# A change to a kernel

A Trainium2 kernel in raw Bass for eight cores. Each change is traced through the code before it is run; then its result is given, and at the end why.

## The inputs

From the reference program:

~~~python
D_MODEL = 4096
BATCH = 4
SEQ = 2048
DEPTH = 1
MIX_WIDTH = D_MODEL
HEAD_DIM = 128
CONV_WIDTH = MIX_WIDTH // 2
GMLP_WIDTH = MIX_WIDTH - CONV_WIDTH
CONV_GROUPS = CONV_WIDTH // HEAD_DIM
GMLP_HEADS = GMLP_WIDTH // HEAD_DIM
CONV_K = 3
CHUNK = 128
D_FF = 4 * D_MODEL
IN_PROJ_WIDTH = 3 * CONV_WIDTH + 2 * GMLP_WIDTH
EPS = 1e-5
kernel_name = "hybrid_shortconv_gmlp_block"
def setup_inputs(seed: int = 0) -> dict:
    key = jax.random.key(seed)
    ks = jax.random.split(key, 13)
    f32 = jnp.float32
    x = jax.random.normal(ks[0], (BATCH, SEQ, D_MODEL), f32)
    mix_norm_g = 1.0 + 0.02 * jax.random.normal(ks[1], (DEPTH, D_MODEL), f32)
    w_in = jax.random.normal(ks[2], (DEPTH, D_MODEL, IN_PROJ_WIDTH), f32) * D_MODEL ** -0.5
    conv_w = jax.random.normal(ks[3], (DEPTH, CONV_K, CONV_WIDTH), f32) * CONV_K ** -0.5
    spatial_w = jax.random.normal(ks[4], (DEPTH, GMLP_HEADS, CHUNK, CHUNK), f32) * (0.5 * CHUNK ** -0.5)
    spatial_b = 1.0 + 0.02 * jax.random.normal(ks[5], (DEPTH, GMLP_HEADS, CHUNK), f32)
    conv_out_norm_g = 1.0 + 0.02 * jax.random.normal(ks[6], (DEPTH, CONV_WIDTH), f32)
    gmlp_out_norm_g = 1.0 + 0.02 * jax.random.normal(ks[7], (DEPTH, GMLP_WIDTH), f32)
    w_out = jax.random.normal(ks[8], (DEPTH, MIX_WIDTH, D_MODEL), f32) * MIX_WIDTH ** -0.5
    mlp_norm_g = 1.0 + 0.02 * jax.random.normal(ks[9], (DEPTH, D_MODEL), f32)
    w_up = jax.random.normal(ks[10], (DEPTH, D_MODEL, D_FF), f32) * D_MODEL ** -0.5
    w_down = jax.random.normal(ks[11], (DEPTH, D_FF, D_MODEL), f32) * D_FF ** -0.5
    final_norm_g = 1.0 + 0.02 * jax.random.normal(ks[12], (D_MODEL,), f32)
    return {"x": x, "mix_norm_g": mix_norm_g, "w_in": w_in, "conv_w": conv_w,
            "spatial_w": spatial_w, "spatial_b": spatial_b,
            "conv_out_norm_g": conv_out_norm_g, "gmlp_out_norm_g": gmlp_out_norm_g,
            "w_out": w_out, "mlp_norm_g": mlp_norm_g, "w_up": w_up, "w_down": w_down,
            "final_norm_g": final_norm_g}
~~~

## The kernel

This version passes the check below. Parts that the changes do not touch are left out, as marked.

~~~python
import numpy as np
from contextlib import ExitStack
import concourse.bass as bass
import concourse.mybir as mybir
from concourse.bass_utils import run_bass_kernel_spmd
F32 = mybir.dt.float32
BF16 = mybir.dt.bfloat16
AF = mybir.ActivationFunctionType
ALU = mybir.AluOpType
AXX = mybir.AxisListType.X
D = 4096
TOK = 1024
NT = 8
KC = 32
CW = 2048
DFF = 16384
EPS = 1e-5
NP = DFF // 256
KN = 6
NK = 10
NPP = NP - KN * NK
NPL = 2 * NPP
NPAR = 112
NWARM = 44
XTW = TOK + 2
NQ = 2 * NK
LASTQ = 2 * NQ - 1
KBX = [(0, 4), (4, 8), (8, 16), (16, 24), (24, 32)]
XS = [(0, 4), (4, 8), (8, 12), (12, 14)]
UP_FIRST = (5, 2, 6, 1, 3, 4, 7)
UP_ORDER = (1, 6, 7, 5, 2, 3, 4)
OPS = (3, 5, 4, 2, 1, 6, 7)
ORDER = (0, 1, 4, 5, 2, 3, 6, 7)
class Steps:
    def __init__(self, nc, es, known):
        self.nc, self.es, self.known = nc, es, known
        self.sems, self.count, self.seen = {}, {}, {}
    def sem(self, name):
        if name not in self.sems:
            self.sems[name] = self.es.enter_context(self.nc.semaphore(name))
            self.count[name] = 0
        return self.sems[name]
    def one(self, name, *key, by=1):
        s = self.sem(name)
        self.count[name] += by
        assert (name, key) not in self.seen, (name, key)
        self.seen[name, key] = self.count[name]
        return s, by
    def dma(self, name, *key):
        return self.one(name, *key, by=16)
    def at(self, name, *key):
        s = self.sem(name)
        return s, self.known[name, key] if self.known else 1
# ... lines 54 to 60 left out
    def spatial(hd):
        return [(("s", hd, h), ("dve_in", "bias", hd, h)) for h in range(2)]
# ... lines 63 to 91 left out
        for half in (1, 0):
# ... lines 93 to 106 left out
        for half in range(2):
# ... lines 108 to 111 left out
GROUPS = psum_groups()
BANK = {k: i % 8 for i, (k, _) in enumerate(GROUPS)}
BANK_FREE = {GROUPS[i][0]: GROUPS[i - 8][1] for i in range(8, len(GROUPS))}
def build(known):
    nc = bass.Bass("TRN2", target_bir_lowering=False)
    dt_in = lambda n, s: nc.dram_tensor(n, s, F32, kind="ExternalInput").ap()
# ... lines 118 to 130 left out
    w_d = dt_in("w_d", [NK * 16, 128, KN * 512])
    w_pl = dt_in("w_pl", [8, 128, NPL * 512])
    out = nc.dram_tensor("out", [TOK, D], F32, kind="ExternalOutput").ap()
    h_d = nc.dram_tensor("h_d", [8, 128, 4096], F32).ap()
    hh_d = nc.dram_tensor("hh_d", [4, 128, 4096], F32).ap()
    a7_d = [[nc.dram_tensor("a7_d%d_%d" % (k, h), [128, 7 * KN * 256], BF16).ap() for h in range(2)]
            for k in range(NK)]
    m_d = [[nc.dram_tensor("m_d%d_%d" % (i, j), [128, 2048], F32).ap() for j in range(4)] for i in range(2)]
    al_d = nc.dram_tensor("al_d", [NPL, 128, TOK], BF16).ap()
    with ExitStack() as es:
        sb = lambda n, s, d: es.enter_context(nc.sbuf_tensor(n, s, d))
        st = Steps(nc, es, known)
        one, dma, at = st.one, st.dma, st.at
        AB_BYTES = 65536 + KC * XTW * 2
        T_BYTES = 46 * 1024
        AB = sb("AB", [128, AB_BYTES // 4], F32)
        TT = sb("TT", [128, T_BYTES // 4], F32)
        WS = sb("ws", [128, 8192], F32)
# ... lines 149 to 152 left out
        ps = [es.enter_context(nc.psum_tensor("ps%d" % i, [128, 512], F32)) for i in range(8)]
        def view(t, lo, n, dt=F32):
            ap = t[:, lo // 4:(lo + n * (4 if dt == F32 else 2) + 3) // 4]
            return ap if dt == F32 else ap.bitcast(dt)[:, 0:n]
        slots = [view(WS, i * 8192, 4096, BF16) for i in range(4)] + \
                [view(TT, 16384 + i * 8192, 4096, BF16) for i in range(2)]
        yT = view(AB, 0, 32768, BF16).rearrange("p (c t) -> p c t", t=TOK)
        XT = view(AB, 65536, KC * XTW, BF16).rearrange("p (c t) -> p c t", t=XTW)
        X2 = view(AB, 65536, 32768, BF16).rearrange("p (c t) -> p c t", t=TOK)
# ... lines 162 to 199 left out
        a21 = view(TT, 13312, 512, BF16)
        ah = [view(t_, lo, 7 * KN * 256, BF16) for t_, lo in ((TT, 11264), (AB, 12288))]
        ah3 = [a.rearrange("p (o i t) -> p o i t", i=KN, t=256) for a in ah]
        AH_CUT = [slice(0, 4 * KN * 256), slice(4 * KN * 256, 7 * KN * 256)]
        W_AT = [[(AB, lo) for lo in (0, 6144, 33792, 39936, 46080, 52224, 58368)],
                [(TT, 32768), (TT, 38912)] + [(WS, 6144 * i) for i in range(5)]]
        wdb = [[view(t_, lo, KN * 512, BF16) for t_, lo in W_AT[s]] for s in range(2)]
        wop = [{3: w[0], 5: w[1], 2: w[2], 4: w[3], 1: w[4], 6: w[5], 7: w[6]} for w in wdb]
        AL_AT = [[(WS, 2048 * i) for i in range(NPL)],
                 [(AB, lo) for lo in (58368, 60416, 62464, 8192, 10240)] + [(TT, 45056), (WS, 30720), (TT, 8192)]]
        al = [[view(t_, lo, TOK, BF16) for t_, lo in p] for p in AL_AT]
        PL_AT = [[(TT, 24576), (TT, 16384), (WS, 16384), (WS, 24576)],
                 [(AB, lo) for lo in (0, 33792, 41984, 50176)]]
        wpl = [[view(t_, lo, NPL * 512, BF16) for t_, lo in p] for p in PL_AT]
        mg = view(TT, 0, 2048)
        mgt = [mg[:, i * 512:(i + 1) * 512] for i in range(4)]
        hs = view(TT, 8192, 512)
        junk2 = view(AB, 64512, 512, BF16)
        gf1 = [view(TT, 45056, 512), view(WS, 30720, 512)]
        hu = [view(TT, 0, 1024), view(TT, 4096, 1024)]
        gf2 = view(TT, 11264, 2048)
        HH_AT = [(TT, 19456), (AB, 12288), (AB, 20480), (WS, 0), (WS, 8192), (WS, 16384), (TT, 32768)]
        hh = [view(t_, lo, 2048).rearrange("p (b c) -> p b c", c=512) for t_, lo in HH_AT]
        g1 = pcol[:, 0:32]
        ga = pcol[:, 32:48]
        gb = pcol[:, 48:64]
# ... lines 226 to 241 left out
        def slot_of(i):
            if i >= UP0:
                p = (i - UP0) // 2
                return (p % 3 if p < NP - 4 else p % 2) * 2 + i % 2
            return i % 4
        half_cols = lambda h: slice(h * 512, (h + 1) * 512)
        pcs = lambda p: slice(p * 342, (p + 1) * 342)
        def blk(Q):
            return Q // 2 if Q < NQ else 2 * NK - 1 - Q // 2
        def at_acc(b, t):
            return acc[:, b, t, :]
        def turn_done(db):
            return [at("turn%d" % t, db) for t in range(NT)]
        def acc_of(dl, m, tp):
            return {3: (2 * dl + 1, tp), 5: (2 * dl + 1, tp), 4: (2 * dl, tp + 4), 2: (2 * dl, tp + 4),
                    1: (2 * dl + 1, tp + 4), 6: (2 * dl + 1, tp + 4), 7: (2 * dl, tp)}[m]
        def mend_tiles(j):
            g, odd = j // 2, j % 2
            dl, tp = g // 4, g % 4
            return dl, tp, [(0, tp + 4, 1), (1, tp + 4, 3)] if odd else [(1, tp, 2), (0, tp, 0)]
        FQ = [(b, t0) for dl in range(2) for half in range(2) for t0 in (2 * half, 2 * half + 4)
              for b in (2 * dl, 2 * dl + 1)]
        def sync_program(e):
            for k in range(4):
                e.dma_start(out=xst[k], in_=xT[k]).then_inc(*dma("x%d" % k, k))
                e.dma_start(out=fst[1][:, half_cols(k)], in_=w_kq[0][:, half_cols(k)]).then_inc(*dma("w0a%d" % k))
            e.dma_start(out=fst[0], in_=w_kq[0][:, 2048:4096]).then_inc(*dma("w0b"))
            for k in (4, 5):
                e.dma_start(out=xst[k], in_=xT[k]).then_inc(*dma("x%d" % k, k))
            def bias_load(hd):
                e.dma_start(out=biasb[hd % 2], in_=sp_b[hd].partition_broadcast(128)).then_inc(
                    *dma("bias%d" % (hd % 2), hd))
# ... lines 274 to 279 left out
            def x_load(db):
                e.dma_start(out=xr[db % 2], in_=x[:, db * 512:(db + 1) * 512].rearrange(
                    "(t p) c -> p t c", p=128)).then_inc(*dma("xr%d" % (db % 2), db))
                e.dma_start(out=g2b[db % 2], in_=g2r[db * 512:(db + 1) * 512].partition_broadcast(128)).then_inc(
                    *dma("g2b%d" % (db % 2), db))
            def turn(db, t):
                e.wait_ge(*at("dve_out", "x2", db, t))
                e.dma_start_transpose(out=X2[:, db * 4:db * 4 + 4, t * 128:(t + 1) * 128], in_=x2t[t]).then_inc(
                    *dma("turn%d" % t, db))
# ... lines 289 to 292 left out
            for db in range(8):
# ... lines 294 to 300 left out
                e.wait_ge(*at("dve_out", "o", db, 0, 7))
                e.dma_start(out=h_d[db].rearrange("p (t c) -> p t c", c=512), in_=xr[db % 2]).then_inc(
                    *dma("h_store%d" % (db % 2), db))
            def store_plain(p):
                quad = {11: A7[1], 22: A7[2], 12: A7[5], 21: A7[6]} if p % 2 else \
                    {11: A7[3], 22: A7[4], 12: a12, 21: a21}
                e.wait_ge(*at("act_up", "q11", p))
                for i, (n, c, h) in enumerate(((11, 0, 0), (21, 0, 1), (12, 1, 0), (22, 1, 1))):
                    if p > 0:
                        e.wait_ge(*at("al_st%d" % i, p - 1))
                    e.dma_start(out=al_d[2 * p + c][:, half_cols(h)], in_=quad[n]).then_inc(*dma("al_st%d" % i, p))
            def store_seven(p):
                k, i = divmod(p - NPP, KN)
                e.wait_ge(*at("dve_up", "a7", p, 7))
                for h in range(2):
                    src = at7_last if p == NP - 1 else at7
                    e.dma_start(out=a7_d[k][h].rearrange("p (o i t) -> p o i t", i=KN, t=256)[:, :, i, :],
                                in_=src[:, :, h * 256:(h + 1) * 256]).then_inc(
                        *dma("a7_last%d" % h if p == NP - 1 else "a7_st%d" % h, p))
            def half_load(h, k, n):
                for c in range(2):
                    if n > 0:
                        e.wait_ge(*at("pe_dn", "m", n, h, (2, 7)[c], 1))
                    e.dma_start(out=ah[h][:, AH_CUT[c]], in_=a7_d[k][h][:, AH_CUT[c]]).then_inc(
                        *dma("ah%d" % (2 * h + c), n))
            for p in range(NP):
                if p == NP - 2:
# ... lines 328 to 330 left out
                    e.dma_start(out=view(WS, 0, NPL * 1024, BF16).rearrange("p (c t) -> p c t", t=TOK),
                                in_=al_d.rearrange("c p t -> p c t")).then_inc(*dma("al", 0))
                if p < NPP:
                    store_plain(p)
# ... lines 335 to 340 left out
            store_seven(NP - 1)
            e.wait_ge(*at("pe_dn", "p22", 0, 3))
            half_load(0, 0, 0)
            for h in range(2):
                e.wait_ge(*at("a7_last%d" % h, NP - 1))
            def hh_load(i):
                t = ORDER[i]
                e.dma_start(out=hh[i % 7], in_=hh_d[:, :, t * 512:(t + 1) * 512].rearrange("b p c -> p b c")).then_inc(
                    *dma("hh%d" % (i % 7), i))
            for Q in range(1, LASTQ - 1, 2):
                if Q != NQ - 1:
                    for h in range(2):
                        half_load(h, blk(Q + 1), Q)
            e.wait_ge(*at("pe_dn", "m", LASTQ - 1, 1, 7, 1))
            e.wait_ge(*at("dve_dn", "mend_g", 15, 1))
            for c in range(NPL):
                e.dma_start(out=al[1][c], in_=al_d[c]).then_inc(*dma("al", 1 + c))
            e.wait_ge(*at("pe_dn", "m", LASTQ, 0, 7, 1))
            e.dma_start(out=gf2, in_=fin_g[2048:4096].partition_broadcast(128)).then_inc(*dma("gf2"))
            for i in range(2):
                e.wait_ge(*at("hh_st%d" % i, 15))
            hh_load(0)
            e.wait_ge(*at("pe_dn", "m", LASTQ, 1, 7, 1))
            for i in range(1, 7):
                hh_load(i)
            def store(t, c0, src):
                w = src.shape[1] * src.shape[2]
                first = (t, c0) == (ORDER[0], 0)
                e.dma_start(out=out[t * 128:(t + 1) * 128, c0:c0 + w].rearrange("p (b c) -> p b c", c=512),
                            in_=src).then_inc(*dma("out_first" if first else "out", t, c0))
# ... lines 371 to 391 left out
        def pool_program(e):
            def w_load(i):
                e.dma_start(out=slots[slot_of(i)], in_=order[i]).then_inc(*dma("slot%d" % slot_of(i), i))
            def first_x(k):
                if k >= 8:
                    e.wait_ge(*at("act_in", "x_sq", k - 8))
                e.dma_start(out=xst[k % 8], in_=xT[k]).then_inc(*dma("xp%d" % (k % 8), k))
            def first_half(i):
                e.dma_start(out=slots[1][:, i * 2048:(i + 1) * 2048], in_=w_kq[1][:, i * 2048:(i + 1) * 2048]).then_inc(
                    *dma("w1%s" % "vu"[i]))
# ... lines 402 to 443 left out
            def pair_load(p):
                for f in range(2):
                    i = UP0 + 2 * p + f
                    old = p - 3 if p < NP - 2 else p - 2
                    if old == 0:
                        e.wait_ge(*at("pe_up", "up", 0, 7))
                    elif old > 0:
                        e.wait_ge(*at("pe_up", "up", old, (3, 4)[f]))
                    w_load(i)
            e.wait_ge(*at("h_store1", 7))
            e.wait_ge(*at("act_out", "sq", 7, 7))
            e.wait_ge(*at("dve_out", "x2", 7, 7))
            for p in range(2, NP - 2):
                pair_load(p)
            def plain_load(n, b):
                e.dma_start(out=wpl[n][b], in_=w_pl[4 * n + b]).then_inc(*dma("wpl%d" % b, n))
            e.wait_ge(*at("pe_up", "up", NP - 5, 4))
            plain_load(0, 1)
            plain_load(0, 0)
            pair_load(NP - 2)
            pair_load(NP - 1)
            def wd_load(Q):
                n, k, dl = Q // NQ, blk(Q), Q % 2
                for j in (0, 2, 1, 3):
                    if Q >= 2:
                        e.wait_ge(*at("pe_dn", "m", Q - 2, 1, (3, 5, 2, 4)[j], 1))
                    elif Q == 1 and j >= 2:
                        e.wait_ge(*at("pe_dn", "p22", 1, 3))
                    e.dma_start(out=wdb[Q % 2][j], in_=w_d[k * 16 + (2 * n + dl) * 4 + j]).then_inc(
                        *dma("wd%d_%d" % (Q % 2, j), Q))
            e.wait_ge(*at("pe_up", "up", NP - 1, 6))
            wd_load(0)
            e.wait_ge(*at("pe_up", "up", NP - 1, 4))
            plain_load(0, 3)
            plain_load(0, 2)
            def untangle(dl, half):
                for tp in (2 * half, 2 * half + 1):
                    e.wait_ge(*at("dve_dn", "acc", LASTQ - 1 + dl, half, 7, tp % 2))
                    t12, t21, t11, t22 = at_acc(2 * dl + 1, tp), at_acc(2 * dl, tp + 4), at_acc(2 * dl, tp), \
                        at_acc(2 * dl + 1, tp + 4)
                    e.tensor_tensor(out=t11, in0=t11, in1=t12, op=ALU.subtract).then_inc(*one("pool_dn", 11, dl, tp))
                    e.tensor_tensor(out=t21, in0=t21, in1=t12, op=ALU.subtract).then_inc(*one("pool_dn", 21, dl, tp))
                    e.wait_ge(*at("pool_dn", 21, dl, tp))
                    e.tensor_tensor(out=t22, in0=t22, in1=t21, op=ALU.subtract).then_inc(*one("pool_dn", 22, dl, tp))
            for Q in range(LASTQ):
                if Q % 2 == 0 and Q not in (0, NQ):
                    e.wait_ge(*at("ah1", Q - 1))
                wd_load(Q + 1)
            untangle(0, 0)
            e.wait_ge(*at("pe_dn", "m", LASTQ - 1, 1, 7, 1))
            for b in range(4):
                plain_load(1, b)
            untangle(0, 1)
            untangle(1, 0)
            untangle(1, 1)
            e.wait_ge(*at("gf2"))
            for t in ORDER:
                e.wait_ge(*at("act_dn", "last", t, 1))
# ... lines 502 to 504 left out
        def act_program(e):
# ... lines 506 to 518 left out
            def root(dst, src, width, bias, *key):
                e.activation(out=dst, in_=src, func=AF.Sqrt, scale=1.0 / width, bias=bias).then_inc(*one(*key))
            def u_gelu(hd, p):
                g = gu[hd % 4][:, half_cols(p)]
                e.wait_ge(*at("dve_in", "u", hd, p))
                e.activation(out=g, in_=g, func=AF.Gelu_apprx_tanh).then_inc(*one("act_in", "u", hd, p))
            def v_gelu(n, t, src):
                e.activation(out=gv[:, t, :], in_=src, func=AF.Gelu_apprx_tanh, scale=inv8[:, t:t + 1]).then_inc(
                    *one("act_in", "v", n, t))
            def spatial(hd):
                for h in range(2):
                    e.wait_ge(*at("dve_in", "gate", hd, h))
                    if hd > 0:
                        e.wait_ge(*at("dve_in", "ysq", hd - 1, h))
                    e.activation(out=sq[h], in_=tb[h], func=AF.Square).then_inc(*one("act_in", "ysq", hd, h))
                    e.activation(out=yT[:, 16 + hd, half_cols(h)], in_=tb[h], func=AF.Copy,
                                 scale=gb[:, hd:hd + 1]).then_inc(*one("act_in", "y", hd, h))
# ... lines 536 to 584 left out
            def copy(src, dst, *key):
                e.activation(out=dst, in_=src, func=AF.Copy).then_inc(*one("act_up", *key))
            def relu(src, dst, *key):
                e.activation(out=dst, in_=src, func=AF.Relu).then_inc(*one("act_up", *key))
            def square(src, dst, *key):
                e.activation(out=dst, in_=src, func=AF.Square).then_inc(*one("act_up", *key))
            def quads(p):
                if p < NPP and p % 2:
                    return {11: A7[1], 22: A7[2], 12: A7[5], 21: A7[6]}
                a = A7_LAST if p == NP - 1 else A7
                return {11: a[3], 22: a[4], 12: a12, 21: a21}
# ... lines 596 to 607 left out
            for p in range(1, NP):
                A, B, C = [ps[BANK[n, p]][:] for n in "ABC"]
# ... lines 610 to 645 left out
            def spill(dl, half):
                for tp in (2 * half, 2 * half + 1):
                    e.wait_ge(*at("dve_dn", "acc", NQ - 2 + dl, half, 7, tp % 2))
                    e.dma_start(out=m_d[dl][tp].rearrange("p (b t c) -> p b t c", b=2, c=512),
                                in_=acc[:, 2 * dl:2 * dl + 2, tp:tp + 5:4, :]).then_inc(*dma("md%d" % (4 * dl + tp)))
            def hs_load(j, n):
                dl, tp, tiles = mend_tiles(j)
                b, t = 2 * dl + tiles[n][0], tiles[n][1]
                if n or j:
                    e.wait_ge(*at("dve_dn", "mend_h", *((j, 0) if n else (j - 1, 1))))
                e.dma_start(out=hs, in_=h_d[b][:, t * 512:(t + 1) * 512]).then_inc(*dma("hs", j, n))
            def mend_load(j):
                dl, tp, tiles = mend_tiles(j)
                if j % 8 == 0:
                    for b in (2 * dl, 2 * dl + 1):
                        if j:
                            e.wait_ge(*at("dve_dn", "mend_g", j - 1, 1))
                        e.dma_start(out=gf1[b % 2], in_=fin_g[b * 512:(b + 1) * 512].partition_broadcast(128)).then_inc(
                            *dma("gf1_%d" % (b % 2), j))
                if j % 2 == 0:
                    for n in range(2):
                        if j > 0:
                            e.wait_ge(*at("hh_st%d" % n, j - 1))
                    e.wait_ge(*at("md%d" % (4 * dl + tp)))
                    e.dma_start(out=mg, in_=m_d[dl][tp]).then_inc(*dma("mg", j))
                hs_load(j, 0)
            def mend(j):
                dl, tp, tiles = mend_tiles(j)
                for n, (bo, t, i) in enumerate(tiles):
# ... lines 675 to 680 left out
                    if n == 0:
                        hs_load(j, 1)
                    e.wait_ge(*at("dve_dn", "mend_g", j, n))
                    e.dma_start(out=hh_d[b][:, t * 512:(t + 1) * 512], in_=mgt[i]).then_inc(*dma("hh_st%d" % n, j))
            def h_load(i):
                b, t0 = FQ[i]
                if i >= 2:
                    e.wait_ge(*at("dve_dn", "fold", i - 2, 1))
                e.dma_start(out=hu[i % 2], in_=h_d[4 + b][:, t0 * 512:(t0 + 2) * 512]).then_inc(*dma("hu%d" % (i % 2), i))
            for Q in (NQ - 2, NQ - 1):
                spill(Q % 2, 0)
                spill(Q % 2, 1)
            mend_load(0)
            for j in range(16):
                mend(j)
                if j < 15:
                    mend_load(j + 1)
            for n in range(2):
                e.wait_ge(*at("hh_st%d" % n, 15))
            for i in range(10):
                h_load(i)
            def finish(t):
                i = ORDER.index(t)
                e.wait_ge(*at("dve_dn", "inv", t))
                e.wait_ge(*at("hh%d" % (i % 7), i))
                e.activation(out=hh[i % 7], in_=hh[i % 7], func=AF.Copy, scale=fin8[:, t:t + 1]).then_inc(
                    *one("act_dn", "x", t))
                e.wait_ge(*at("pool_dn", "g", t))
                v = acc[:, 0:2, t, :]
                e.activation(out=v, in_=v, func=AF.Copy, scale=fin8[:, t:t + 1]).then_inc(*one("act_dn", "low", t))
            junk_free = ("act_dn", "mend", 15, 1)
            for i, (t, b) in enumerate([(t, b) for t in ORDER for b in range(4)]):
                if i in (0, 1, 4, 5, 8, 9):
                    h_load(10 + 2 * (i // 4) + i % 4)
                e.wait_ge(*at("dve_dn", "last", t, b))
                e.wait_ge(*at(*junk_free))
                junk_free = ("act_dn", "last", t, b)
                e.activation(out=junk2, in_=at_acc(b, t), func=AF.Square,
                             accum_out=statp[:, t * 8 + 4 + b:t * 8 + 5 + b]).then_inc(*one("act_dn", "last", t, b))
                u = ORDER[i // 4 - 1]
                if b == 1 and i > 4:
                    e.wait_ge(*at("dve_dn", "sum", u))
                    root(fin8[:, u:u + 1], fin8[:, u:u + 1], D, EPS, "act_dn", "root", u)
                if b == 2 and i > 4:
                    finish(u)
            t = NT - 1
# ... lines 727 to 736 left out
        def dve_program(e):
            def add(dst, a, b, key, op=ALU.add):
                e.tensor_tensor(out=dst, in0=a, in1=b, op=op).then_inc(*one(*key))
# ... lines 740 to 776 left out
            def u_scale(hd, p, src):
                e.tensor_tensor(out=gu[hd % 4][:, half_cols(p)], in0=src, in1=inv_bc[:, 2 + p * 512:514 + p * 512],
                                op=ALU.mult).then_inc(*one("dve_in", "u", hd, p))
            def u_piece(hd, p):
                e.wait_ge(*at("pe_in", "u", hd, p))
                if p == 0:
                    e.wait_ge(*at("dve_in", "gate", hd - 4, 1))
                u_scale(hd, p, ps[BANK["u", hd, p]][:])
# ... lines 785 to 862 left out
            def x2_scale(db, t):
                if db > 0:
                    e.wait_ge(*at("turn%d" % t, db - 1))
                e.scalar_tensor_tensor(out=x2t[t], in0=xr[db % 2][:, t, :], scalar=guard[:, t:t + 1], in1=g2b[db % 2],
                                       op0=ALU.mult, op1=ALU.mult).then_inc(*one("dve_out", "x2", db, t))
            def x_sum(n, i0, i1):
                r = slice(i0, i1)
                o, a, b, op = {1: (S1, x11, x22, ALU.add), 6: (S6, x11, x12, ALU.add), 7: (S7, x21, x22, ALU.add),
                               3: (x12, x12, x22, ALU.subtract), 4: (x21, x21, x11, ALU.subtract)}[n]
                e.tensor_tensor(out=o[:, r], in0=a[:, r], in1=b[:, r], op=op).then_inc(*one("dve_up", "x", n, i0))
            def w_sum(p, n):
                f0, f1 = [slots[slot_of(UP0 + 2 * p + f)] for f in range(2)]
                b11, b12, b21, b22 = f0[:, 0:2048], f0[:, 2048:4096], f1[:, 0:2048], f1[:, 2048:4096]
                s1, s2, s5 = wsum[p % 2]
                o, a, b, op = {5: (s5, b11, b12, ALU.add), 2: (s2, b21, b22, ALU.add), 1: (s1, b11, b22, ALU.add),
                               6: (b21, b21, b11, ALU.subtract), 7: (b12, b12, b22, ALU.subtract)}[n]
                e.tensor_tensor(out=o, in0=a, in1=b, op=op).then_inc(*one("dve_up", "w", p, n))
            def w_here(p):
                for i in (UP0 + 2 * p, UP0 + 2 * p + 1):
                    e.wait_ge(*at("slot%d" % slot_of(i), i))
            LAST_X = [((6, 0), (6, 1)), ((6, 2), (6, 3)), ((7, 0), (7, 1)), ((7, 2),), (), (), (), ()]
# ... lines 884 to 953 left out
            def mlp_scale():
                e.reduce_sum(out=tmp8, in_=statp[:].rearrange("p (t b) -> p t b", b=8), axis=AXX).then_inc(
                    *one("dve_up", "scale", 0))
                e.wait_ge(*at("dve_up", "scale", 0))
                e.tensor_scalar(out=tmp8, in0=tmp8, scalar1=1.0 / D, scalar2=EPS, op0=ALU.mult, op1=ALU.add).then_inc(
                    *one("dve_up", "scale", 1))
                for i in range(2):
                    e.wait_ge(*at("dve_up", "scale", 1 + i))
                    add(tmp8, tmp8, guard, ("dve_up", "scale", 2 + i), ALU.mult)
                e.wait_ge(*at("dve_up", "scale", 3))
                e.reciprocal(out=inv2m, in_=tmp8).then_inc(*one("dve_up", "inv2m"))
            M = {n: ps[BANK["up", 0, n]][:] for n in UP_FIRST}
# ... lines 966 to 1004 left out
            def next_sum(p, n):
                if p + 1 < NP:
                    if n == 1:
                        w_here(p + 1)
                    if n in (1, 2, 5):
                        e.wait_ge(*at("pe_up", "up", p - 1, n))
                    w_sum(p + 1, n)
            for p in range(1, NP):
                A, B, C, E = [ps[BANK[n, p]][:] for n in "ABCE"]
# ... lines 1014 to 1039 left out
            def wd_sum(Q, n):
                o = wop[Q % 2]
                r, a, b, op = {6: (6, 2, 3, ALU.add), 3: (3, 3, 5, ALU.subtract), 1: (1, 2, 5, ALU.add),
                               7: (7, 4, 5, ALU.add), 4: (4, 4, 2, ALU.subtract)}[n]
                if n == 6:
                    for j in range(4):
                        e.wait_ge(*at("wd%d_%d" % (Q % 2, j), Q))
                    if Q >= 2:
                        e.wait_ge(*at("pe_dn", "m", Q - 2, 1, 7, 1))
                add(o[r], o[a], o[b], ("dve_dn", "w", Q, n), op)
            def evict(dst, src, *key):
                e.tensor_copy(out=dst, in_=src).then_inc(*one(*key))
            for dl in range(2):
                for tp in range(4):
                    pa, pb = ps[BANK["pa", dl, tp]][:], ps[BANK["pb", dl, tp]][:]
                    t12 = at_acc(2 * dl + 1, tp)
                    e.wait_ge(*at("pe_dn", "p12", dl, tp))
                    evict(t12, pa, "dve_dn", "p12", dl, tp)
                    e.wait_ge(*at("pe_dn", "p21", dl, tp))
                    e.wait_ge(*at("dve_dn", "p12", dl, tp))
                    add(at_acc(2 * dl, tp + 4), pb, t12, ("dve_dn", "p21", dl, tp))
                    e.wait_ge(*at("pe_dn", "p11", dl, tp))
                    evict(at_acc(2 * dl, tp), pa, "dve_dn", "p11", dl, tp)
                    e.wait_ge(*at("pe_dn", "p22", dl, tp))
                    evict(at_acc(2 * dl + 1, tp + 4), pb, "dve_dn", "p22", dl, tp)
                    if (dl, tp) == (0, 0):
                        sevens(NP - 1)
                    if dl == 1:
                        for m in ((6,), (3,), (1, 7), (4,))[tp]:
                            wd_sum(0, m)
            def h_add(v, t, c, *key):
                e.scalar_tensor_tensor(out=v, in0=v, scalar=inv2m[:, t:t + 1], in1=c, op0=ALU.mult,
                                       op1=ALU.add).then_inc(*one("dve_dn", *key))
            def mend_step(j, r):
                dl, tp, tiles = mend_tiles(j)
                subs = [(3, 1)] if j % 2 else [(0, 2), (1, 2)]
                if r in (1, 2) and r <= len(subs):
                    a, b = subs[r - 1]
                    if j % 2 == 0:
                        e.wait_ge(*at("mg", j))
                    add(mgt[a], mgt[a], mgt[b], ("dve_dn", "mend_s", j, r - 1), ALU.subtract)
                if r in (3, 10):
                    n = 0 if r == 3 else 1
                    bo, t, i = tiles[n]
                    e.wait_ge(*at("hs", j, n))
                    e.wait_ge(*at("dve_dn", "mend_s", j, len(subs) - 1))
                    h_add(mgt[i], t, hs, "mend_h", j, n)
                if r in (5, 12):
                    n = 0 if r == 5 else 1
                    bo, t, i = tiles[n]
                    e.wait_ge(*at("act_dn", "mend", j, n))
                    e.wait_ge(*at("gf1_%d" % bo, j // 8 * 8))
                    add(mgt[i], mgt[i], gf1[bo], ("dve_dn", "mend_g", j, n), ALU.mult)
            def fold(i, x):
                b, t0 = FQ[i]
                e.wait_ge(*at("pool_dn", 22, b // 2, t0 % 4 + x))
                if x == 0:
                    e.wait_ge(*at("hu%d" % (i % 2), i))
                h_add(at_acc(b, t0 + x), t0 + x, hu[i % 2][:, x * 512:(x + 1) * 512], "fold", i, x)
            unit = ("dve_dn", "p22", 1, 3)
            for Q in range(2 * NQ):
                dl = Q % 2
                sums = dict(zip((1, 4, 7, 9, 11) if dl else (5, 7, 9, 11, 13), (6, 3, 1, 7, 4)))
                for half in range(2):
                    folds = dict(zip((4, 5, 7, 8, 10, 11, 12, 13), [(4 * half + i, x) for i in range(4) for x in range(2)]))
                    e.wait_ge(*at(*unit))
                    unit = ("dve_dn", "acc", Q, half, 7, 1)
                    for r, (m, x) in enumerate([(m, x) for m in OPS for x in range(2)]):
                        tp = 2 * half + x
                        v = at_acc(*acc_of(dl, m, tp))
                        bank = ps[BANK["w" if m in (5, 2, 6) else "z", Q, half, x]][:]
                        e.wait_ge(*at("pe_dn", "m", Q, half, m, x))
                        if Q // 2 == NK and m == 3:
                            e.wait_ge(*at("md%d" % (4 * dl + tp)))
                        if m in (5, 2, 6):
                            e.wait_ge(*at("dve_dn", "acc", Q, half, {5: 3, 2: 4, 6: 1}[m], x))
                        if Q // 2 == NK and m in (3, 4, 1, 7):
                            evict(v, bank, "dve_dn", "acc", Q, half, m, x)
                        else:
                            add(v, bank, v, ("dve_dn", "acc", Q, half, m, x))
                        if half == 1 and Q < LASTQ and r in sums:
                            wd_sum(Q + 1, sums[r])
                        if half == 0 and 0 <= Q - NQ - 2 < 16:
                            mend_step(Q - NQ - 2, r)
                        if Q == LASTQ and r in folds:
                            fold(*folds[r])
            def inverse(t):
                e.wait_ge(*at("act_dn", "root", t))
                e.reciprocal(out=fin8[:, t:t + 1], in_=fin8[:, t:t + 1]).then_inc(*one("dve_dn", "inv", t))
            def both(t):
                v = acc[:, 2:4, t, :]
                e.wait_ge(*at("dve_dn", "inv", t))
                e.wait_ge(*at("gf2"))
                e.scalar_tensor_tensor(out=v, in0=v, scalar=fin8[:, t:t + 1],
                                       in1=gf2[:, 1024:2048].rearrange("p (b c) -> p b c", c=512), op0=ALU.mult,
                                       op1=ALU.mult).then_inc(*one("dve_dn", "both", t))
            for i, (t, b) in enumerate([(t, b) for t in ORDER for b in range(4)]):
                if i in (0, 1, 4, 5, 8, 9, 12, 13):
                    f = 8 + 2 * (i // 4) + i % 4
                    fold(f, 0)
                    fold(f, 1)
                v = at_acc(b, t)
                e.wait_ge(*at("pe_dn", "last", t, b))
                if b == 0:
                    e.wait_ge(*at("dve_dn", "fold", 7, 1))
                if b >= 2:
                    e.wait_ge(*at("dve_dn", "fold", 8 + i // 8 * 2 + b - 2, 1))
                e.scalar_tensor_tensor(out=v, in0=ps[BANK["last", t, b]][:], scalar=inv2m[:, t:t + 1], in1=v,
                                       op0=ALU.mult, op1=ALU.add).then_inc(*one("dve_dn", "last", t, b))
                if (t, b) == (NT - 1, 3):
                    e.wait_ge(*at("act_dn", "last", t, 2))
                    e.reduce_sum(out=tmp8[:, 0:1], in_=statp[:, t * 8:t * 8 + 7], axis=AXX).then_inc(
                        *one("dve_dn", "rest0"))
# ... lines 1153 to 1155 left out
                u = ORDER[i // 4 - 1]
                if b == 1 and i > 4:
                    e.wait_ge(*at("act_dn", "last", u, 3))
                    e.reduce_sum(out=fin8[:, u:u + 1], in_=statp[:, u * 8:u * 8 + 8], axis=AXX).then_inc(
                        *one("dve_dn", "sum", u))
                if b == 2 and i > 4:
                    inverse(u)
                    both(u)
# ... lines 1164 to 1170 left out
        def pe_program(e):
            def begin(*key):
                if key in BANK_FREE:
                    e.wait_ge(*at(*BANK_FREE[key]))
                return ps[BANK[key]]
# ... lines 1176 to 1179 left out
            def run(bank, pairs, name, *key, first=True, last=True, again=False):
                for i, (l, r) in enumerate(pairs):
                    mm = e.matmul(bank, lhsT=l, rhs=r, start=first and i == 0, stop=last and i == len(pairs) - 1,
                                  skip_group_check=again)
                mm.then_inc(*one(name, *key))
            def slot_here(i):
                e.wait_ge(*at("slot%d" % slot_of(i), i))
                return slots[slot_of(i)]
            for q, (k0, k1) in enumerate(KBX):
# ... lines 1189 to 1212 left out
                for i in range(8):
                    hd, p = i // 2, i % 2
                    run(begin("u0", q, i)[:], [(sl[:, off + k * 512 + hd * 128:off + k * 512 + hd * 128 + 128],
                                                XT[:, k0 + k, 2 + p * 512:514 + p * 512]) for k in range(n)],
                        "pe_in", "u0", q, i)
            def in_piece(slot, lo, n, name, *key):
                run(begin(*key)[:, 0:n], [(slot[:, kc * 128:(kc + 1) * 128], XT[:, kc, lo:lo + n]) for kc in range(KC)],
                    name, *key)
            def sums(bank, *key):
                for t in range(NT):
                    mm = e.matmul(bank[:, t:t + 1], lhsT=sqacc[:, t * 128:(t + 1) * 128], rhs=ones_f[:, 0:1],
                                  start=True, stop=True)
                mm.then_inc(*one(*key))
            def spatial(hd):
                for h in range(2):
                    bank = begin("s", hd, h)
                    if hd == 0:
                        e.wait_ge(*at("pool_in"))
                    if h == 0:
                        e.wait_ge(*at("act_in", "v", hd // 4, 7))
                    for ck in range(4):
                        c = h * 4 + ck
                        mm = e.matmul(bank[:, ck * 128:ck * 128 + 128], lhsT=gv[:, c, hd % 4 * 128:hd % 4 * 128 + 128],
                                      rhs=wm3[:, hd, :], start=True, stop=True)
                    mm.then_inc(*one("pe_in", "s", hd, h))
# ... lines 1238 to 1290 left out
            def w_of(p, n):
                f0, f1 = [slots[slot_of(UP0 + 2 * p + f)] for f in range(2)]
                return {1: wsum[p % 2][0], 2: wsum[p % 2][1], 5: wsum[p % 2][2], 3: f0[:, 0:2048], 7: f0[:, 2048:4096],
                        6: f1[:, 0:2048], 4: f1[:, 2048:4096]}[n]
            def product(p, n, bank, i0=0, i1=16, first=True, last=True, again=False):
                w = w_of(p, n)
                for i in range(i0, i1):
                    mm = e.matmul(bank[:], lhsT=w[:, i * 128:(i + 1) * 128], rhs=xop[n][:, i], start=first and i == i0,
                                  stop=last and i == i1 - 1, skip_group_check=again)
                return mm
# ... lines 1301 to 1319 left out
            for p in range(1, NP):
                A, B, C, E = [ps[BANK[n, p]] for n in "ABCE"]
# ... lines 1322 to 1336 left out
            def plain(n, b, t, bank, first, *key):
                w = wpl[n][b]
                run(bank[:], [(a[:, t * 128:(t + 1) * 128], w[:, c * 512:(c + 1) * 512]) for c, a in enumerate(al[n])],
                    "pe_dn", *key, first=first, again=not first)
            e.wait_ge(*at("al", 0))
            for dl in range(2):
                for b in (2 * dl + 1, 2 * dl):
                    e.wait_ge(*at("wpl%d" % b, 0))
                for tp in range(4):
                    pa, pb = begin("pa", dl, tp), ps[BANK["pb", dl, tp]]
# ... lines 1347 to 1353 left out
            def loaded(Q):
                k = Q // 2
                if k == 0:
                    return 0
                return NQ - 3 if k == NK else 2 * k - 1
            for Q in range(2 * NQ):
                for half in range(2):
                    for m in OPS:
# ... lines 1362 to 1367 left out
                        for x in range(2):
# ... lines 1369 to 1371 left out
                                bank = ps[BANK[kind, Q, half, x]]
                                e.wait_ge(*at("dve_dn", "acc", Q, half, {4: 3, 2: 5, 1: 4, 6: 2, 7: 1}[m], x))
                            w = wop[Q % 2][m]
                            run(bank[:], [(ah3[half][:, OPS.index(m), i, x * 128:(x + 1) * 128],
                                           w[:, i * 512:(i + 1) * 512]) for i in range(KN)],
                                "pe_dn", "m", Q, half, m, x, first=m in (3, 5, 6), again=m not in (3, 5, 6))
            e.wait_ge(*at("al", NPL))
            for b in range(4):
                e.wait_ge(*at("wpl%d" % b, 1))
            for t in ORDER:
                for b in range(4):
                    plain(1, b, t, begin("last", t, b), True, "last", t, b)
        with nc.Block() as block:
            block.sync(sync_program)
            block.gpsimd(pool_program)
# ... lines 1387 to 1390 left out
def build_nc():
    return build(build(None)[1])[0]
# ... lines 1393 to 1447 left out
~~~

## The check

Each version is built for the chip and then run in the instruction-level simulator with its race detector on. The run must end, and the outputs must be finite and agree with the reference within bounds. A version can fail by a data race, a semaphore race, a deadlock, NaN or inf, wrong values, a read of memory that it has not written, or a refusal by the build. The simulator fills memory that was never written with NaN and refuses most reads of bytes that still belong to an earlier tile.

## Change 1, to the kernel above

~~~diff
--- before.py
+++ after.py
@@ -137,6 +137,7 @@
             for k in range(NK)]
     m_d = [[nc.dram_tensor("m_d%d_%d" % (i, j), [128, 2048], F32).ap() for j in range(4)] for i in range(2)]
     al_d = nc.dram_tensor("al_d", [NPL, 128, TOK], BF16).ap()
+    wpl_d = nc.dram_tensor("wpl_d", [8, 128, NPL * 512], BF16).ap()
     with ExitStack() as es:
         sb = lambda n, s, d: es.enter_context(nc.sbuf_tensor(n, s, d))
         st = Steps(nc, es, known)
@@ -216,7 +217,7 @@
         hs = view(TT, 8192, 512)
         junk2 = view(AB, 64512, 512, BF16)
         gf1 = [view(TT, 45056, 512), view(WS, 30720, 512)]
-        hu = [view(TT, 0, 1024), view(TT, 4096, 1024)]
+        hu = [view(t_, lo, 1024) for t_, lo in ((TT, 0), (TT, 4096), (TT, 27648), (AB, 28672), (WS, 24576), (TT, 40960))]
         gf2 = view(TT, 11264, 2048)
         HH_AT = [(TT, 19456), (AB, 12288), (AB, 20480), (WS, 0), (WS, 8192), (WS, 16384), (TT, 32768)]
         hh = [view(t_, lo, 2048).rearrange("p (b c) -> p b c", c=512) for t_, lo in HH_AT]
@@ -261,6 +262,9 @@
             return dl, tp, [(0, tp + 4, 1), (1, tp + 4, 3)] if odd else [(1, tp, 2), (0, tp, 0)]
         FQ = [(b, t0) for dl in range(2) for half in range(2) for t0 in (2 * half, 2 * half + 4)
               for b in (2 * dl, 2 * dl + 1)]
+        H_SEQ = (0, 1, 2, 3, 8, 4, 5, 9, 10, 11, 12, 13, 6, 7, 14, 15)
+        H_BUF = dict(zip(H_SEQ, (0, 1, 0, 1, 2, 0, 1, 5, 3, 4, 2, 0, 1, 5, 3, 4)))
+        H_OLD = {2: 0, 3: 1, 4: 2, 5: 3, 12: 8, 13: 4, 6: 5, 7: 9, 14: 10, 15: 11}
         def sync_program(e):
             for k in range(4):
                 e.dma_start(out=xst[k], in_=xT[k]).then_inc(*dma("x%d" % k, k))
@@ -351,10 +355,27 @@
                 if Q != NQ - 1:
                     for h in range(2):
                         half_load(h, blk(Q + 1), Q)
+            def al_load(c):
+                e.dma_start(out=al[1][c], in_=al_d[c]).then_inc(*dma("al", 1 + c))
+            def plain_load(b):
+                e.dma_start(out=wpl[1][b], in_=wpl_d[4 + b]).then_inc(*dma("wpl%d" % b, 1))
+            e.wait_ge(*at("dve_dn", "mend_g", 15, 1))
+            e.wait_ge(*at("plc", 7))
+            for c in (5, 6, 7):
+                al_load(c)
+            e.wait_ge(*at("pe_dn", "m", LASTQ - 1, 1, 5, 1))
+            plain_load(0)
+            al_load(3)
+            al_load(4)
+            e.wait_ge(*at("pe_dn", "m", LASTQ - 1, 1, 2, 1))
+            plain_load(1)
+            e.wait_ge(*at("pe_dn", "m", LASTQ - 1, 1, 1, 1))
+            plain_load(2)
+            e.wait_ge(*at("pe_dn", "m", LASTQ - 1, 1, 6, 1))
+            plain_load(3)
             e.wait_ge(*at("pe_dn", "m", LASTQ - 1, 1, 7, 1))
-            e.wait_ge(*at("dve_dn", "mend_g", 15, 1))
-            for c in range(NPL):
-                e.dma_start(out=al[1][c], in_=al_d[c]).then_inc(*dma("al", 1 + c))
+            for c in (0, 1, 2):
+                al_load(c)
             e.wait_ge(*at("pe_dn", "m", LASTQ, 0, 7, 1))
             e.dma_start(out=gf2, in_=fin_g[2048:4096].partition_broadcast(128)).then_inc(*dma("gf2"))
             for i in range(2):
@@ -455,11 +476,15 @@
             e.wait_ge(*at("dve_out", "x2", 7, 7))
             for p in range(2, NP - 2):
                 pair_load(p)
-            def plain_load(n, b):
-                e.dma_start(out=wpl[n][b], in_=w_pl[4 * n + b]).then_inc(*dma("wpl%d" % b, n))
+                if p % 4 == 0 and p // 4 in range(3, 11):
+                    i = p // 4 - 3
+                    e.dma_start(out=wpl_d[i], in_=w_pl[i]).then_inc(*dma("plc", i))
+            def plain_load(b):
+                e.dma_start(out=wpl[0][b], in_=wpl_d[b]).then_inc(*dma("wpl%d" % b, 0))
+            e.wait_ge(*at("plc", 7))
             e.wait_ge(*at("pe_up", "up", NP - 5, 4))
-            plain_load(0, 1)
-            plain_load(0, 0)
+            plain_load(1)
+            plain_load(0)
             pair_load(NP - 2)
             pair_load(NP - 1)
             def wd_load(Q):
@@ -474,8 +499,8 @@
             e.wait_ge(*at("pe_up", "up", NP - 1, 6))
             wd_load(0)
             e.wait_ge(*at("pe_up", "up", NP - 1, 4))
-            plain_load(0, 3)
-            plain_load(0, 2)
+            plain_load(3)
+            plain_load(2)
             def untangle(dl, half):
                 for tp in (2 * half, 2 * half + 1):
                     e.wait_ge(*at("dve_dn", "acc", LASTQ - 1 + dl, half, 7, tp % 2))
@@ -490,9 +515,6 @@
                     e.wait_ge(*at("ah1", Q - 1))
                 wd_load(Q + 1)
             untangle(0, 0)
-            e.wait_ge(*at("pe_dn", "m", LASTQ - 1, 1, 7, 1))
-            for b in range(4):
-                plain_load(1, b)
             untangle(0, 1)
             untangle(1, 0)
             untangle(1, 1)
@@ -684,9 +706,10 @@
                     e.dma_start(out=hh_d[b][:, t * 512:(t + 1) * 512], in_=mgt[i]).then_inc(*dma("hh_st%d" % n, j))
             def h_load(i):
                 b, t0 = FQ[i]
-                if i >= 2:
-                    e.wait_ge(*at("dve_dn", "fold", i - 2, 1))
-                e.dma_start(out=hu[i % 2], in_=h_d[4 + b][:, t0 * 512:(t0 + 2) * 512]).then_inc(*dma("hu%d" % (i % 2), i))
+                if i in H_OLD:
+                    e.wait_ge(*at("dve_dn", "fold", H_OLD[i], 1))
+                e.dma_start(out=hu[H_BUF[i]], in_=h_d[4 + b][:, t0 * 512:(t0 + 2) * 512]).then_inc(
+                    *dma("hu%d" % H_BUF[i], i))
             for Q in (NQ - 2, NQ - 1):
                 spill(Q % 2, 0)
                 spill(Q % 2, 1)
@@ -697,7 +720,15 @@
                     mend_load(j + 1)
             for n in range(2):
                 e.wait_ge(*at("hh_st%d" % n, 15))
-            for i in range(10):
+            for i in H_SEQ[:4]:
+                h_load(i)
+            e.wait_ge(*at("pe_dn", "m", LASTQ, 0, 7, 1))
+            for i in H_SEQ[4:7]:
+                h_load(i)
+            e.wait_ge(*at("pe_dn", "m", LASTQ, 1, 5, 1))
+            h_load(9)
+            e.wait_ge(*at("pe_dn", "m", LASTQ, 1, 7, 1))
+            for i in (10, 11, 12):
                 h_load(i)
             def finish(t):
                 i = ORDER.index(t)
@@ -710,8 +741,8 @@
                 e.activation(out=v, in_=v, func=AF.Copy, scale=fin8[:, t:t + 1]).then_inc(*one("act_dn", "low", t))
             junk_free = ("act_dn", "mend", 15, 1)
             for i, (t, b) in enumerate([(t, b) for t in ORDER for b in range(4)]):
-                if i in (0, 1, 4, 5, 8, 9):
-                    h_load(10 + 2 * (i // 4) + i % 4)
+                for f in {4: (7,), 8: (13, 6), 12: (14, 15)}.get(i, ()):
+                    h_load(f)
                 e.wait_ge(*at("dve_dn", "last", t, b))
                 e.wait_ge(*at(*junk_free))
                 junk_free = ("act_dn", "last", t, b)
@@ -1094,14 +1125,15 @@
                 b, t0 = FQ[i]
                 e.wait_ge(*at("pool_dn", 22, b // 2, t0 % 4 + x))
                 if x == 0:
-                    e.wait_ge(*at("hu%d" % (i % 2), i))
-                h_add(at_acc(b, t0 + x), t0 + x, hu[i % 2][:, x * 512:(x + 1) * 512], "fold", i, x)
+                    e.wait_ge(*at("hu%d" % H_BUF[i], i))
+                h_add(at_acc(b, t0 + x), t0 + x, hu[H_BUF[i]][:, x * 512:(x + 1) * 512], "fold", i, x)
             unit = ("dve_dn", "p22", 1, 3)
             for Q in range(2 * NQ):
                 dl = Q % 2
                 sums = dict(zip((1, 4, 7, 9, 11) if dl else (5, 7, 9, 11, 13), (6, 3, 1, 7, 4)))
                 for half in range(2):
-                    folds = dict(zip((4, 5, 7, 8, 10, 11, 12, 13), [(4 * half + i, x) for i in range(4) for x in range(2)]))
+                    folds = {11: (8, 0), 12: (8, 1), 2: (2, 0), 3: (2, 1), 6: (3, 0), 7: (3, 1)} if half else \
+                        {3: (0, 0), 4: (0, 1), 6: (1, 0), 7: (1, 1)}
                     e.wait_ge(*at(*unit))
                     unit = ("dve_dn", "acc", Q, half, 7, 1)
                     for r, (m, x) in enumerate([(m, x) for m in OPS for x in range(2)]):
@@ -1123,6 +1155,8 @@
                             mend_step(Q - NQ - 2, r)
                         if Q == LASTQ and r in folds:
                             fold(*folds[r])
+            LAST_FOLDS = {3: (9,), 6: (4,), 7: (5,), 10: (10,), 11: (11,), 14: (12,), 16: (13,), 20: (6,), 22: (7,),
+                          24: (14,), 26: (15,)}
             def inverse(t):
                 e.wait_ge(*at("act_dn", "root", t))
                 e.reciprocal(out=fin8[:, t:t + 1], in_=fin8[:, t:t + 1]).then_inc(*one("dve_dn", "inv", t))
@@ -1134,16 +1168,12 @@
                                        in1=gf2[:, 1024:2048].rearrange("p (b c) -> p b c", c=512), op0=ALU.mult,
                                        op1=ALU.mult).then_inc(*one("dve_dn", "both", t))
             for i, (t, b) in enumerate([(t, b) for t in ORDER for b in range(4)]):
-                if i in (0, 1, 4, 5, 8, 9, 12, 13):
-                    f = 8 + 2 * (i // 4) + i % 4
+                for f in LAST_FOLDS.get(i, ()):
                     fold(f, 0)
                     fold(f, 1)
                 v = at_acc(b, t)
                 e.wait_ge(*at("pe_dn", "last", t, b))
-                if b == 0:
-                    e.wait_ge(*at("dve_dn", "fold", 7, 1))
-                if b >= 2:
-                    e.wait_ge(*at("dve_dn", "fold", 8 + i // 8 * 2 + b - 2, 1))
+                e.wait_ge(*at("dve_dn", "fold", FQ.index((b, t // 2 * 2)), 1))
                 e.scalar_tensor_tensor(out=v, in0=ps[BANK["last", t, b]][:], scalar=inv2m[:, t:t + 1], in1=v,
                                        op0=ALU.mult, op1=ALU.add).then_inc(*one("dve_dn", "last", t, b))
                 if (t, b) == (NT - 1, 3):
~~~

### Trace

1. The diff in order.
 - `wpl_d`: new DRAM tensor, bf16, `[8, 128, 4096]`, since `NPP` = 64 - 60 = 4 and `NPL` = 8.
 - `hu`: six 4096-byte buffers instead of two: TT 0, TT 4096, TT 27648, AB 28672, WS 24576, TT 40960.
 - `H_SEQ`, `H_BUF`, `H_OLD`: load order, buffer and predecessor of each fold.
 - sync: the `al[1]` loads are split; the `wpl[1]` loads move here, read `wpl_d`, and increment `wpl0..3` under key 1.
 - pool: eight casting copies on `plc`; `plain_load(b)` for `wpl[0]` reads `wpl_d`, key 0 of `wpl0..3`; the second-set loads are removed.
 - act: `h_load` uses the tables, with new waits on `pe_dn`.
 - DVE: `fold` uses the tables; new `folds` and `LAST_FOLDS`; one fold wait per final tile.

2. `wpl_d` production. The added line runs for `p % 4 == 0 and p // 4 in range(3, 11)`: p = 12, 16, ..., 40, so i = 0..7, eight copies. All are inside `range(2, NP - 2)` = 2..61. `plc` is incremented by pool only, and key 7 is 8 * 16 = 128, the full total, so no partial count can meet it. An F32 to BF16 DMA is a cast, which the Trainium skill's DMA page gives to GpSimd only; this one is on `pool_program`. The later loads from `wpl_d` are bf16 to bf16 and are legal on sync. Both readers wait for `plc` 7. This part holds.

3. Are the early `al[1]` loads clear of old readers? Chunks 5, 6, 7 lie at TT 45056, WS 30720 and TT 8192, which are `gf1[0]`, `gf1[1]` and `hs`. `wdb[1]` ends at TT 45056 and WS 30720, so none of its weights overlaps them. `mend_g` 15,1 is the last reader of `gf1`; `mend_h` 15,1 reads `hs` earlier on the same DVE queue, and `add(mgt[i], mgt[i], gf1[bo], ...)` follows it. The wait on `mend_g` 15,1 covers all three.

4. `wpl[1]` against the set-0 weights of Q = 38, whose operands start at AB 0 (op 3), 6144 (5), 33792 (2), 39936 (4), 46080 (1), 52224 (6), 58368 (7), each 6144 bytes.
 - b = 0: 0..8192 and chunks 3, 4 at 8192..12288 need ops 3 and 5; the wait is on op 5.
 - b = 1: 33792..41984 needs 2 and 4; `OPS` is 3,5,4,2, and the wait is on 2.
 - b = 2: 41984..50176 needs 4 and 1; the wait is on 1.
 - b = 3: 50176..58368 needs 1 and 6; the wait is on 6.
 - Chunks 0..2: 58368..64512 need op 7, and the wait is on 7.
 All waits are on half 1, the last reader. MATMULs complete in order by the Trainium skill's TensorE page, so each wait covers the earlier operations. The addresses are safe.

5. What values do the `wpl` waits take? `one` does `self.count[name] += by` and `self.seen[name, key] = self.count[name]` at the moment when the Python line is executed. `at` returns `self.known[name, key]` in the second build, from the `seen` of the first. Values therefore follow the order in which programs are traced, not run time. The printed order is `block.sync(sync_program)` and then `block.gpsimd(pool_program)`.
 Before the change both keys were created in `pool_program`, key 0 first: key 0 = 16, key 1 = 32.
 After it, `sync_program` executes `.then_inc(*dma("wpl%d" % b, 1))` first: count 0 to 16, so `known["wpl0", (1,)]` = 16. Then `pool_program` executes the `plain_load` with key 0: 16 to 32, so `known["wpl0", (0,)]` = 32. The same holds for `wpl1..3`.

6. Follow that at run time. PE, before the first plain products:
 `for b in (2 * dl + 1, 2 * dl): e.wait_ge(*at("wpl%d" % b, 0))`, so for dl = 0 it waits for `wpl1` >= 32. Pool's `plain_load(1)` raises `wpl1` to 16. The only other increment is sync's `plain_load(1)`, behind `e.wait_ge(*at("pe_dn", "m", LASTQ - 1, 1, 2, 1))`, Q = 38 on PE. PE reaches Q = 38 only after the plain products. So PE waits for sync, and sync waits for PE.

7. Could anything else raise `wpl1`, or renumber it? In the printed code the name is used only by those two loads. The printed methods of `Steps` (`sem`, `one`, `dma`, `at`) keep one counter per name and do not sort by key; lines 54 to 60 are left out. Some pool lines are also left out, 402 to 443 among them, but the diff's edits of `plain_load` touch only printed lines. The kernel elsewhere uses distinct names for the two queues, as with `x%d` on sync and `xp%d` on pool. A deferred trace that put gpsimd before sync would change the numbers; the printed calls give sync first. The cycle stands.

8. Remaining places, briefly. `hu` keys: the act issue order is 0,1,2,3, 8,4,5, 9, 10,11,12, then 7, 13, 6, 14, 15. Within each buffer this agrees with `H_OLD`: buffer 0 takes 0, 2, 4, 13; buffer 1 takes 1, 3, 5, 6; buffer 2 takes 8, 12; buffer 5 takes 9, 7; buffer 3 takes 10, 14; buffer 4 takes 11, 15. All are counted on act alone.
 Spaces: TT 27648..31744 lies in `ah[0]`, with a wait on half 0 op 7 of `LASTQ`. TT 40960..45056 lies in set 1's op 5, with a wait on half 1 op 5. AB 28672 is in `ah[1]` and WS 24576 is op 7's weight; both wait on half 1 op 7. None meets `gf2` (TT 11264..19456) or an `hh` buffer.

9. Fold order. Final tile i = 3 (t 0, b 3) needs fold 9, run at i = 3; i = 18 (t 2, b 2) needs 12, run at 14; i = 24 (t 6, b 0) needs 6, run at 20. `FQ.index((b, t // 2 * 2))` names those. Load 7 waits for fold 9 at act i = 4, and DVE runs fold 9 at its i = 3, so no cycle arises there.

10. Weighing. The addresses and fold tables hold. The moved `wpl` key-1 loads are numbered ahead of key 0, so PE's first plain wait asks for 32 when 16 can arrive. That is met on every schedule, well before the tail code and before any output store. The forecast is a hang, with the numbering order of the two programs as the only reservation.

Verdict before the run: it deadlocks (chance of passing: 4 in 100).

### Result

The version deadlocked.

~~~text
DeadlockException: Deadlock detected!
simulate(): machine quiescent with 5 timeline(s) still parked — deadlock:
  Core 0: PE waits for SP, SP waits for DVE, DVE waits for PE.
  Core 0: PE is stuck at I-18721 (EventSemaphore, just before kernel.py:1212): wpl1 (Sem152) is 16 and must be >= 32. SP I-650 (DMACopy, kernel.py:361) would add 16, but comes 162 instructions after I-488, where SP is stuck.
  Core 0: SP is stuck at I-488 (EventSemaphore, just before kernel.py:321): dve_up (Sem137) is 1031 and must be >= 1036. DVE I-34126 (TensorTensor, kernel.py:770) would add 1, but comes 10 instructions after I-34116, where DVE is stuck; 4 more instructions would add to it.
  Core 0: DVE is stuck at I-34116 (EventSemaphore, just before kernel.py:1082): pe_dn (Sem146) is 0 and must be >= 1. PE I-18731 (Matmult, kernel.py:1212) would add 1, but comes 10 instructions after I-18721, where PE is stuck; 1183 more instructions would add to it.
  Core 0: PL is stuck at I-1264 (EventSemaphore, just before kernel.py:497): pe_dn (Sem146) is 0 and must be >= 32. PE I-18731 (Matmult, kernel.py:1212) would add 1, but comes 10 instructions after I-18721, where PE is stuck; 1183 more instructions would add to it.
  Core 0: ACT is stuck at I-29696 (EventSemaphore, just before kernel.py:671): dve_dn (Sem149) is 0 and must be >= 644. DVE I-34117 (TensorCopy, kernel.py:1082) would add 1, but comes 1 instruction after I-34116, where DVE is stuck; 1529 more instructions would add to it.
~~~

## Trying a fix

Steps 5 and 6 found this: PE needs `wpl1` at 32, key 0's value, but pool supplies only 16; SP's other 16 lies behind its `dve_up` wait. The same numbering slip gives `at("al", NPL)` 64, although the reordered loads total 144. Both need correcting.

~~~diff
--- before.py
+++ after.py
@@ -359,5 +359,5 @@
                 e.dma_start(out=al[1][c], in_=al_d[c]).then_inc(*dma("al", 1 + c))
             def plain_load(b):
-                e.dma_start(out=wpl[1][b], in_=wpl_d[4 + b]).then_inc(*dma("wpl%d" % b, 1))
+                e.dma_start(out=wpl[1][b], in_=wpl_d[4 + b]).then_inc(*dma("al", NPL + 1 + b))
             e.wait_ge(*at("dve_dn", "mend_g", 15, 1))
             e.wait_ge(*at("plc", 7))
@@ -1406,7 +1406,5 @@
                                            w[:, i * 512:(i + 1) * 512]) for i in range(KN)],
                                 "pe_dn", "m", Q, half, m, x, first=m in (3, 5, 6), again=m not in (3, 5, 6))
-            e.wait_ge(*at("al", NPL))
-            for b in range(4):
-                e.wait_ge(*at("wpl%d" % b, 1))
+            e.wait_ge(*at("al", 3))
             for t in ORDER:
                 for b in range(4):
~~~

Each `wpl` semaphore now has only pool's load, so key 0 is 16. All second-set loads count on `al`: 16 + 8 * 16 + 4 * 16 = 208. `al_load(2)` is last, so key 3 is that full total and PE waits for every chunk and weight. No semaphore is added. The remaining risk is a left-out user of `al` or a race in the new buffers; their printed addresses and fold order agree. Chance of passing: 88 in 100.

The patched version passed the check.

The run confirms that the deadlock is gone and that the patched version passes; it was not run on a chip. The patch cures the fault: `wpl0`..`wpl3` keep pool's load alone, and PE waits for `al` at 208. It gives up only separate counts for the four weight loads, and no overlap, since PE already waited for all of them before the first product of the second plain set. No run tested the step from `at("al", NPL)` to `at("al", 3)` alone, so the need for it rests on the arithmetic.

## Why change 1 failed

The rule comes from the code: `one` does `self.count[name] += by` and records the running total while the Python programs are traced, so a key's value follows trace order and not run order. Before the change both keys of each `wpl` name were issued by pool, key 0 first, so the two orders matched; the `al` loads ran in key order, so key `NPL` carried the full total.

The second rule concerns a group of loads on one semaphore: only the key traced last carries the full total, and a wait on an earlier key leaves later loads uncovered. The failing wait can never be met, so a chip would stall too (not run).

The trace in hindsight. The forecast was right. Steps 5 and 6 decided it, and both hold: the message shows the wait that they derive. The result closes the doubt in step 7 about the left-out lines and about a different trace order.

SP stood earlier than the `LASTQ - 1` wait of step 6, but its load was behind that wait as well.

One fault was missed. The split of the `al[1]` loads within sync, in a new order, renumbers `al` as well: keys 6, 7, 8 become 32, 48, 64, then keys 4, 5 become 80, 96, and keys 1, 2, 3 become 112, 128, 144. PE's `at("al", NPL)` therefore asked for 64 of 144, leaving the chunks without a full wait. The failing run stopped before that wait. The patched version puts the four weight loads on `al` too and waits on key 3, which is then 208.

To carry over. When loads that share a counted semaphore are moved to another engine's program or reordered, recount the recorded value of every key in trace order and compare it with the order at run time, including which key now carries the full total.
